# A change to a kernel

A Trainium2 kernel in raw Bass. Each change is traced through the code before it is run; then its result is given, and at the end why.

## The inputs

From the reference program:

~~~python
D_MODEL = 1024
BATCH = 1
SEQ = 1024
DEPTH = 1
DEC_BATCH = 8
DEC_SEQ = 4
PAST_LEN = 1024
PAGE_SIZE = 128
N_BRANCH = 4
BR_WIDTH = D_MODEL // 4
CHUNK = 128
A_GROUPS = 4
A_GDIM = BR_WIDTH // A_GROUPS
SC_WIDTH = 3
CF_WIDTH = 31
SB_HEADS = 4
SB_HDIM = BR_WIDTH // SB_HEADS
SB_BIAS_INIT = -6.0
Q_BLOCK = 128
D_FF = 2816
FFN_CONV = 3
PLE_DIM = 256
EPS = 1e-6
A_COLS = 2 * BR_WIDTH
B_COLS = 3 * BR_WIDTH
C_COLS = 2 * BR_WIDTH
D_COLS = 3 * BR_WIDTH
G_COLS = N_BRANCH * D_MODEL
IN_COLS = A_COLS + B_COLS + C_COLS + D_COLS + G_COLS
SPLITS = (A_COLS, A_COLS + B_COLS, A_COLS + B_COLS + C_COLS, A_COLS + B_COLS + C_COLS + D_COLS)
kernel_name = "hybrid_gated_branch_decoder_step"
~~~

The reference program's inputs, by name, type and shape:

~~~text
x_prompt: float32 [1, 1024, 1024]
x_sample: float32 [8, 4, 1024]
p_prompt: float32 [1, 1, 1024, 256]
p_sample: float32 [1, 8, 4, 256]
cache_k: float32 [1, 80, 128, 4, 64]
cache_v: float32 [1, 80, 128, 4, 64]
page_table: int32 [8, 8]
state_conv_b: float32 [1, 8, 2, 256]
state_conv_c: float32 [1, 8, 30, 256]
state_ffn_conv: float32 [1, 8, 2, 5632]
g_mix: float32 [1, 1024]
w_in: float32 [1, 1024, 6656]
ln_v_g: float32 [1, 256]
ln_v_b: float32 [1, 256]
w_sp: float32 [1, 4, 128, 128]
b_sp: float32 [1, 4, 128]
conv_b_w: float32 [1, 3, 256]
conv_c_w: float32 [1, 31, 256]
ln_c_g: float32 [1, 256]
ln_c_b: float32 [1, 256]
sb_bias: float32 [1, 4]
w_br: float32 [1, 4, 256, 1024]
w_o: float32 [1, 1024, 1024]
g_ffn: float32 [1, 1024]
w_up: float32 [1, 1024, 5632]
ffn_conv_w: float32 [1, 3, 5632]
w_down: float32 [1, 2816, 1024]
g_ple: float32 [1, 1024]
w_ple_gate: float32 [1, 1024, 1024]
w_ple: float32 [1, 256, 1024]
g_final: float32 [1024]
~~~

## The kernel

This version passes the check below. Parts that the changes do not touch are left out, as marked.

~~~python
from contextlib import ExitStack
import numpy as np
import concourse.bass as bass
from concourse import mybir
F32 = mybir.dt.float32
F32R = mybir.dt.float32r
I32 = mybir.dt.int32
ALU = mybir.AluOpType
ACT = mybir.ActivationFunctionType
P = 128
D_MODEL = 1024
KT = D_MODEL // P
# ... lines 13 to 15 left out
T = TP + NS
CH = T // 3
NCH = 3
# ... lines 19 to 23 left out
GROUPS = (5, 5, 4, 4, 4)
# ... lines 25 to 29 left out
N_MIX = 20
N_GATE = 32
# ... lines 32 to 44 left out
def hybrid_layer(nc, d):
# ... lines 46 to 49 left out
    with ctx:
# ... lines 51 to 73 left out
        g_cols = {n: small[:, 8 * i:8 * i + 8] for i, n in enumerate(("mix", "ffn", "ple", "final"))}
# ... lines 75 to 128 left out
        gate = at("gate", [P, NCH, CH], F32, Q0 + 66688)
        gate_late = at("gate_late", [P, NCH, CH], F32, Q0 + 33792)
# ... lines 131 to 137 left out
        p_lo = [at(f"p_lo{t}", [P, T], F32R, spare[t]) for t in range(2)]
        p_hi = [at(f"p_hi{t}", [P, T], F32R, spare[2 + t]) for t in range(2)]
# ... lines 140 to 146 left out
        w_in = [sem("w_in0"), sem("w_in1")]
        w_high = sem("w_high")
        w_split = sem("w_split")
# ... lines 150 to 155 left out
        a_full = sem("a_full")
# ... lines 157 to 194 left out
        g_used = sem("g_used")
        m_high = sem("m_high")
# ... lines 197 to 201 left out
        p_high, p_ready = sem("p_high"), sem("p_ready")
        phases = [("w_mix", 0, N_MIX, 1024), ("w_gate", 0, N_GATE, 1280), ("w_o", 0, KT, 1024)]
# ... lines 204 to 208 left out
        first_tile = []
        n_tiles = 0
        for _, _, n, _ in phases:
            first_tile.append(n_tiles)
# ... lines 213 to 215 left out
        for name, _, n, _ in phases:
            if name in ("w_mix", "w_up"):
                done_with.append((a_full, na))
# ... lines 219 to 223 left out
        def tokens(c):
            return slice(c * CH, (c + 1) * CH)
# ... lines 226 to 235 left out
        def normed_tiles(ph):
            return sum(n for name, _, n, _ in phases[:ph] if name in ("w_mix", "w_gate", "w_up"))
        def d_tiles(ph):
            return sum(n for name, _, n, _ in phases[:ph] if name not in ("w_mix", "w_up"))
        UP = [3 + 2 * g for g in range(len(GROUPS))]
        DOWN = [4 + 2 * g for g in range(len(GROUPS))]
        PLE = len(phases) - 1
# ... lines 243 to 253 left out
        def width(i):
            return slice(offset(i), QC) if i < NU else slice(0, P)
# ... lines 256 to 289 left out
        def _(sp):
            def weights(ph, p0=0, p1=None):
                name, t0, n, cols = phases[ph]
                b = first_tile[ph]
                p1 = n // 2 if p1 is None else p1
# ... lines 295 to 298 left out
                with sp.Fori(p0, p1) as p:
                    for j in range(2):
                        sp.wait_ge(w_split, p * 2 + (b + j - 1))
                        one(p, j)
            h = KT // 2
            sp.dma_start(X[:, :h, tokens(0)], d["x"][0, :, :h]).then_inc(x_in[0], 16)
            sp.dma_start(X[:, h:, tokens(0)], d["x"][0, :, h:]).then_inc(x_half_in, 16)
# ... lines 306 to 308 left out
            for j in range(2):
                sp.dma_start(X[:, :, tokens(1 + j)], d["x"][1 + j]).then_inc(x_in[1 + j], 16)
# ... lines 311 to 321 left out
            for n in range(8, 13):
                sp.wait_ge(w_split, n - 1)
# ... lines 324 to 332 left out
            for s in range(SLOTS):
                if s in tile_at:
                    n = tile_at[s]
                    sp.wait_ge(w_split, n - 1)
# ... lines 337 to 343 left out
            sp.wait_ge(g_used, 3 * 24)
# ... lines 345 to 349 left out
            for ph in range(2, PLE):
                weights(ph)
                if ph == UP[-1]:
                    sp.wait_ge(d_read, 3 * d_tiles(DOWN[-1]))
                    for t in range(2):
                        sp.dma_start(p_in[t][:], d["p"][:, t, :]).then_inc(p_land, 16)
            weights(PLE)
            for c in range(NCH):
                for h in range(2):
                    sp.wait_ge(n_t, 24 * 3 + 8 * c + 4 * h + 4)
                    t = slice(4 * h, 4 * h + 4)
                    sp.dma_start(d["y"][t, :, tokens(c)].rearrange("t p n -> p t n"),
                                 X[:, t, tokens(c)]).then_inc(out_y, 16)
            sp.wait_ge(out_y, 16 * 6)
        @block.gpsimd
        def _(pool):
            def lows(n, c):
                nt = norm_bufs[n][3]
                for t in range(KT):
# ... lines 369 to 372 left out
                    pool.tensor_tensor(h_lo[:, t, tokens(c)], nt[:, t % 4, :],
                                       h_hi[:, t, tokens(c)], ALU.subtract).then_inc(n_lo, 1)
            def split_tile(ph, p, j):
                cols, b = phases[ph][3], first_tile[ph]
                pool.wait_ge(w_in[j], p * 16 + 16 * (b // 2 + 1))
                raw, hi, lo = w_raw[:, j, 0:cols], w_hi[:, j, 0:cols], w_lo[:, j, 0:cols]
                pool.tensor_tensor(hi, raw, one_col.to_broadcast([P, cols]), ALU.mult
                                   ).then_inc(w_high, 1)
                pool.wait_ge(w_high, p * 2 + (b + j + 1))
                pool.tensor_tensor(lo, raw, hi, ALU.subtract).then_inc(w_split, 1)
            def split(ph, p0=0, p1=None, norm=None):
                p1 = phases[ph][2] // 2 if p1 is None else p1
                def one(p, j):
                    split_tile(ph, p, j)
                if p0 == 0:
                    for j in range(2):
                        if ph > 0:
                            s, first = done_with[ph - 1]
                            pool.wait_ge(s, 3 * (first + phases[ph - 1][2] - 1 + j))
                        one(0, j)
                        if norm is not None:
# ... lines 394 to 399 stand in the diff
                        pool.wait_ge(s, p * 6 + 3 * (first + j - 1))
                        one(p, j)
            pool.wait_ge(consts_in, 16 * 6)
            split(0, 0, 4, norm=0)
            for i in range(-1, NU + 2):
                j = i + 1
                if j < NU:
                    w = width(j)
                    pool.wait_ge(sp_high, j + 1)
                    pool.tensor_tensor(spl_lo[:, j % 3, w], spl[:, j % 3, w], spl_hi[:, j % 3, w],
                                       ALU.subtract).then_inc(sp_ready, 1)
                if chunk_done_by(i) is not None and chunk_done_by(i)[1] == NCH - 1:
                    n = chunk_done_by(i)[0] + 2
                    pool.wait_ge(a_full, 3 * (n - 1))
                    split_tile(0, n // 2, n % 2)
            pool.wait_ge(mixc_in, 16 * 5)
            pool.affine_select(out=wsp[:], in_=wsp[:], compare_op=ALU.is_ge, fill=0.0, base=0,
                               pattern=[[0, 4], [1, P]], channel_multiplier=-1
                               ).then_inc(tables_masked, 1)
            pool.affine_select(out=wss[:], in_=wss[:], compare_op=ALU.is_ge, fill=0.0, base=0,
                               pattern=[[0, 4], [1, NS]], channel_multiplier=-1
                               ).then_inc(tables_masked, 1)
            split(0, 6)
            for ph in range(1, len(phases)):
                split(ph, norm={UP[0]: 1, PLE: 2}.get(ph))
        @block.tensor
        def _(pe):
            def product(j, blocks, rhs_hi, rhs_lo, out, full):
                last = 3 * len(blocks) - 1
                m = 0
                for i, b in enumerate(blocks):
                    wh = w_hi[:, j, b * P:(b + 1) * P]
                    wl = w_lo[:, j, b * P:(b + 1) * P]
                    for w_, r_ in ((wh, rhs_hi(i)), (wh, rhs_lo(i)), (wl, rhs_hi(i))):
                        mm = pe.matmul(out, w_, r_, start=(m == 0), stop=(m == last))
                        m += 1
                mm.then_inc(full, 1)
            def norm_sum(n, c):
                m = NCH * n + c
                pe.wait_ge(n_add, adds(n, 8 * c + 7 if n == 0 else 21 + c))
                if m >= 2:
# ... lines 441 to 447 stand in the diff
                            norm_sum(0, c1)
                    if c == 0:
                        pe.wait_ge(w_split, p * 2 + (b + j + 1))
                    if norm is not None:
                        for t in (6, 7):
                            pe.wait_ge(*lows_done(KT * (NCH * norm + c) + t))
                    if norm != 0:
# ... lines 455 to 460 stand in the diff
                    n, c = 6 + v // NCH, v % NCH
                    if m == 0:
                        if c == 0:
                            pe.wait_ge(w_split, n + 1)
                        pe.wait_ge(a_read, 3 * n + c - 2)
                    blk, kind = divmod(m, 3)
                    w_ = (w_lo if kind == 2 else w_hi)[:, n % 2, blk * P:(blk + 1) * P]
                    r_ = (h_lo if kind == 1 else h_hi)[:, blk, tokens(c)]
# ... lines 469 to 476 stand in the diff
                        first(c)
                    product(j, blocks, lambda i: rhs_hi(i, c), lambda i: rhs_lo(i, c),
                            ps[:, 3 + c, 0:CH], d_full)
                    if norm is not None and c >= 1:
                        norm_sum(norm, c - 1)
                if norm is not None:
                    norm_sum(norm, NCH - 1)
            def transpose(src, n, bank):
                blk = n % 9
                w_ = P if blk < 8 else NS
                if n >= 2:
                    pe.wait_ge(tr_read, n - 1)
                for t in range(2):
                    mm = pe.transpose(ps[0:w_, bank, t * P:(t + 1) * P],
                                      src[:, t, blk * P:blk * P + w_], ident[:])
                mm.then_inc(tr_full, 1)
            pe.wait_ge(consts_in, 16 * 6)
            for n in range(6):
                a_tile(n // 2, n % 2, 0, n, norm=0 if n == 0 else None)
# ... lines 496 to 501 left out
            def scores(i):
# ... lines 503 to 507 left out
                if i < NU:
                    h, qc, kb = units[i]
                    r = slice(HD * (h % 2), HD * (h % 2) + HD)
                    kc = slice(kb * P, (kb + 1) * P)
                    qs = slice(qc * QC + offset(i), (qc + 1) * QC)
# ... lines 513 to 652 left out
            for n in range(18, 20):
                a_tile(n // 2, n % 2, 0, n)
            pe.wait_ge(o_read, chains_before(STEPS))
            pe.wait_ge(z_read, STEPS)
            def norm_of_c(m):
# ... lines 658 to 660 left out
                if m % 2 == 0:
                    pe.wait_ge(c_conv, 2)
                    for t in range(2):
                        mm = pe.matmul(ps[:, 6, 0:CH], mean256[:], cv[:, t, tokens(c)],
# ... lines 665 to 672 left out
            for br in range(4):
                s = br % 2
                pe.wait_ge(slot_ready, br + 1)
                def gate_and_branch(p, after=None):
                    for j in range(2):
                        a_tile(p, j, first_tile[1] + 8 * br, p * 2 + (N_MIX + 8 * br + j))
                        d_tile(j, p * 2 + (8 * br + j), (8, 9),
                               lambda i, c: slot_hi[:, s, i, tokens(c)],
                               lambda i, c: slot_lo[:, s, i, tokens(c)])
                        if after is not None:
                            after(p * 2 + j)
# ... lines 684 to 690 left out
                with pe.Fori(1 if br == 0 else 0, KT // 2) as p:
                    gate_and_branch(p)
            def o_tile(p, j, norm=None, first=None):
                pe.wait_ge(w_split, p * 2 + (first_tile[2] + j + 1))
                d_tile(j, p * 2 + (d_tiles(2) + j), range(8),
                       lambda i, c: h_hi[:, i, tokens(c)], lambda i, c: h_lo[:, i, tokens(c)],
                       norm, first)
            o_tile(0, 0, first=lambda c: pe.wait_ge(m_ready, c + 1))
            o_tile(0, 1)
            with pe.Fori(1, KT // 2 - 1) as p:
# ... lines 701 to 703 left out
            o_tile(KT // 2 - 1, 1, norm=1)
            for g, size in enumerate(GROUPS):
                if g == 0:
                    a_tile(0, 0, first_tile[UP[0]], normed_tiles(UP[0]), norm=1)
                    a_tile(0, 1, first_tile[UP[0]], normed_tiles(UP[0]) + 1)
                with pe.Fori(1 if g == 0 else 0, UPS[g]) as f:
                    for j in range(2):
                        a_tile(f, j, first_tile[UP[g]], f * 2 + (normed_tiles(UP[g]) + j))
                last = g == len(GROUPS) - 1
                where = hidden_slots(g)
                def down_tile(p, j, norm=None):
                    pe.wait_ge(w_split, p * 2 + (first_tile[DOWN[g]] + j + 1))
                    d_tile(j, p * 2 + (d_tiles(DOWN[g]) + j), range(size),
                           lambda i, c: hid_hi[:, where[i], tokens(c)],
                           lambda i, c: hid_lo[:, where[i], tokens(c)], norm)
                if last:
                    dn = d_tiles(DOWN[g])
                    pe.wait_ge(w_split, first_tile[DOWN[g]] + 1)
                    pe.wait_ge(hid_ready, FT - 1)
                    for half in range(2):
                        if half:
                            pe.wait_ge(hid_ready, FT)
                        for c in range(NCH):
                            if not half:
                                pe.wait_ge(d_read, dn * 3 + (c - 2))
                            for i in (range(size - 1, size) if half else range(size - 1)):
                                wh, wl = (w_[:, 0, i * P:(i + 1) * P] for w_ in (w_hi, w_lo))
                                hh, hl = (b[:, where[i], tokens(c)] for b in (hid_hi, hid_lo))
                                for n, (w_, r_) in enumerate(((wh, hh), (wh, hl), (wl, hh))):
                                    mm = pe.matmul(ps[:, 3 + c, 0:CH], w_, r_,
                                                   start=(i == 0 and n == 0),
                                                   stop=(half == 1 and n == 2))
                            if half:
                                mm.then_inc(d_full, 1)
                else:
                    pe.wait_ge(hid_ready, sum(GROUPS[:g + 1]))
                    down_tile(0, 0)
                down_tile(0, 1)
                with pe.Fori(1, KT // 2 - 1) as p:
                    down_tile(p, 0)
# ... lines 744 to 762 stand in the diff
                act.wait_ge(n_add, i + (27 * n + 1))
                act.activation(norm_bufs[n][0][:, c, :], x, ACT.Square).then_inc(n_sq, 1)
            def squares_of_tile(n, p, j, done, count, chunks=range(NCH)):
                for c in chunks:
                    act.wait_ge(done, p * 6 + (count + 3 * j + c + 1))
                    square(n, p * 6 + (3 * j + c), c,
                           X[:, bass.ds(p * 2 + j, 1), tokens(c)].rearrange("p a n -> p (a n)"))
            def root(n, c):
                m = NCH * n + c
                act.wait_ge(n_sum, m + 1)
                act.activation(norm_bufs[n][2][:, c, :], ps[:, 6 + m % 2, 0:CH], ACT.Sqrt,
                               bias=eps_col).then_inc(n_std, 1)
            def highs(n, c):
                for t in range(KT):
                    act.wait_ge(n_t, 8 * (NCH * n + c) + t + 1)
                    act.activation(h_hi[:, t, tokens(c)], norm_bufs[n][3][:, t % 4, :], ACT.Copy
                                   ).then_inc(n_hi, 1)
            def squares_and_norm(n, ph):
                count = 3 * d_tiles(ph)
                with act.Fori(0, KT // 2 - 1) as p:
                    for j in range(2):
                        squares_of_tile(n, p, j, d_read, count)
                p = KT // 2 - 1
                act.preload_act_table_set("sqrt_and_others")
                squares_of_tile(n, p, 0, d_read, count)
                squares_of_tile(n, p, 1, d_read, count, (0, 1))
                root(n, 0)
                highs(n, 0)
                squares_of_tile(n, p, 1, d_read, count, (2,))
                for c in (1, 2):
                    root(n, c)
                    highs(n, c)
            def evacuate_chunk(a, c, dst, func=ACT.Copy):
                act.wait_ge(a_full, a * 3 + (c + 1))
                act.activation(dst[:, tokens(c)], ps[:, c, 0:CH], func).then_inc(a_read, 1)
            def evacuate(a, dst, func=ACT.Copy, after=lambda c: None):
                for c in range(NCH):
                    evacuate_chunk(a, c, dst, func)
                    after(c)
            def evacuate_padded(a, dst, pad, after=lambda c: None):
                for c in range(NCH):
                    act.wait_ge(a_full, a * 3 + (c + 1))
# ... lines 805 to 811 left out
                    after(c)
            def squares_of_chunk(c):
                act.wait_ge(x_in[c], 16)
                for t in range(KT):
# ... lines 816 to 818 left out
                    square(0, i, i % 3, X[:, t, tokens(c)])
            act.preload_act_table_set("sqrt_and_others")
            squares_of_chunk(0)
            act.wait_ge(consts_in, 16 * 6)
            root(0, 0)
# ... lines 824 to 826 left out
            for c in (1, 2):
                root(0, c)
# ... lines 829 to 834 left out
            def softplus_part(i):
# ... lines 836 to 842 left out
                act.activation(out, out, ACT.Exp, scale=-1.0).then_inc(lch, 1)
# ... lines 844 to 852 left out
            act.preload_act_table_set("natural_log_exp_and_others")
            for i in range(-2, NU + 2):
# ... lines 855 to 858 left out
                if chunk_done_by(i) is not None:
# ... lines 860 to 864 left out
            def turn(n, c):
                s, second = divmod(3 * (n - 10) + c, 2)
                if not second and s <= N_PAGES:
                    act.preload_act_table_set("natural_log_exp_and_others")
                    softplus_part(NU + s)
                if second and 1 <= s <= N_PAGES + 1:
                    act.preload_act_table_set("natural_log_exp_and_others")
# ... lines 872 to 903 left out
            def gates(p, j, a, used, gate=gate, after=lambda c: None):
                for c in range(NCH):
                    act.wait_ge(a_full, p * 6 + ((a + j) * 3 + c + 1))
                    if not (isinstance(p, int) and p == 0 and used + j == 0):
                        act.wait_ge(g_used, p * 6 + ((used + j) * 3 + c - 2))
                    act.activation(gate[:, c, :], ps[:, c, 0:CH], ACT.Sigmoid).then_inc(a_read, 1)
                    after(c)
            act.wait_ge(out_va, 16)
            for br in range(4):
                if br == 2:
                    for m in range(KT):
                        gates(m // 2, m % 2, N_MIX + 16, 16)
                        c = m // 2
                        if c < NCH and m % 2 == 0:
                            act.wait_ge(c_cent, c + 1)
                            act.activation(csq[:], cv[:, :, tokens(c)], ACT.Square
# ... lines 920 to 923 left out
                                act.wait_ge(c_norm, c)
                            act.activation(cstd[:], ps[:, 7, 0:CH], ACT.Sqrt, bias=eps_col
                                           ).then_inc(c_std, 1)
                        if m == 2 * NCH - 1:
                            act.wait_ge(c_norm, NCH)
                            for t in range(2):
                                act.activation(cv[:, t, :], cv[:, t, :], ACT.Silu,
                                               scale=ln_c[:, t:t + 1], bias=ln_c[:, 2 + t:3 + t]
                                               ).then_inc(c_act, 1)
                    continue
                if br == 0:
                    for j in range(2):
                        gates(0, j, N_MIX, 0)
                with act.Fori(1 if br == 0 else 0, KT // 2 - (br == 3)) as p:
                    for j in range(2):
                        gates(p, j, N_MIX + 8 * br, 8 * br, gate_late if br == 3 else gate)
            gates(KT // 2 - 1, 0, N_MIX + 24, 24, gate_late)
            others, final = slice(0, KT - 1), KT - 1
            def high_of_others(c):
# ... lines 943 to 950 stand in the diff
            squares_and_norm(1, 2)
            def up_tile(f, j, a, tile):
                buf = up[:, j, :]
                act.wait_ge(up_used, f * 2 + (tile + j + 1))
                act.activation(sample_states(buf, 2), as_samples(
                    ffn_state[:, bass.ds(f * 2 + (tile + j), 1), :].rearrange("p a n -> p (a n)")),
                    ACT.Copy)
                evacuate_padded(f * 2 + (a + j), buf, 2)
            def hidden(f, g, tile, slot):
                up_tile(f, 0, normed_tiles(UP[g]), 2 * tile)
                up_tile(f, 1, normed_tiles(UP[g]), 2 * tile)
                act.wait_ge(up_used, f * 2 + (2 * tile + 3))
                act.activation(cu[:, 0, :], cu[:, 0, :], ACT.Silu).then_inc(ga_act, 1)
                act.wait_ge(prod_ready, f + (tile + 1))
                act.activation(hid_hi[:, bass.ds(slot, 1), 0:TP].rearrange("p a n -> p (a n)"),
                               cu[:, 1, 0:TP], ACT.Copy)
                act.activation(as_samples(hid_hi[:, bass.ds(slot, 1), TP:T]
                                          .rearrange("p a n -> p (a n)")),
                               cu[:, 1, TP:].rearrange("p (b t) -> p b t", b=NB)[:, :, 2:],
                               ACT.Copy).then_inc(hid_h, 1)
            f0 = 0
            for g in range(len(GROUPS)):
                own_tiles = sum(GROUPS[:g + 1]) - f0
                with act.Fori(0, own_tiles) as f:
                    hidden(f, g, f0, f)
                if g + 1 < len(GROUPS):
                    hidden(own_tiles, g, f0, AHEAD[g + 1])
                f0 += UPS[g]
            act.wait_ge(up_used, 2 * FT + 2)
            act.dma_start(d["ffn_last"], ffn_last[:]).then_inc(out_last, 16)
            act.wait_ge(p_land, 16 * 2)
# ... lines 982 to 994 stand in the diff
            chain = [0]
            def link(ins):
                ins.then_inc(dch, 1)
                chain[0] = chain[0] + 1
                dve.wait_ge(dch, chain[0])
            class Loop:
                def __init__(self, start, end, per):
                    self.start, self.end, self.per = start, end, per
                def __enter__(self):
                    self.before = chain[0]
                    self.loop = dve.Fori(self.start, self.end)
                    i = self.loop.__enter__()
                    chain[0] = (i - self.start) * self.per + self.before if self.start else \
                        i * self.per + self.before
                    return i
                def __exit__(self, *a):
                    self.loop.__exit__(*a)
                    chain[0] = self.before + (self.end - self.start) * self.per
            def clear_sums(n):
                dve.memset(norm_bufs[n][1][:], 0.0).then_inc(n_add, 3)
            def add_square(n, i, c, s):
                dve.wait_ge(n_sq, i + (24 * n + 1))
                dve.wait_ge(n_add, i + (27 * n + (3 if n == 0 else 1)))
                total = norm_bufs[n][1][:, c, :]
                dve.tensor_tensor(total, total, norm_bufs[n][0][:, s, :], ALU.add
                                  ).then_inc(n_add, 1)
            def scale(n, c, gains, last=False):
                m = NCH * n + c
                rstd = norm_bufs[n][2][:, c, :]
                dve.wait_ge(n_std, m + 1)
                link(dve.reciprocal(rstd, rstd))
                def low(t):
                    dve.wait_ge(n_hi, KT * m + t + 1)
                    dve.tensor_tensor(h_lo[:, t, tokens(c)], norm_bufs[n][3][:, t % 4, :],
                                      h_hi[:, t, tokens(c)], ALU.subtract).then_inc(n_lo_dve, 1)
                for t in range(KT):
                    i = KT * m + t
                    if not last and t - 2 in DVE_LOWS:
                        low(t - 2)
                    if not last and i >= 4:
                        dve.wait_ge(*lows_done(i - 4))
                    x = X[:, t, tokens(c)]
                    dve.scalar_tensor_tensor(out=x if last else norm_bufs[n][3][:, t % 4, :],
                                             in0=x, scalar=gains[:, t:t + 1], in1=rstd,
                                             op0=ALU.mult, op1=ALU.mult).then_inc(n_t, 1)
                if not last:
                    low(KT - 1)
            def add_chunk(ph, base, p, j, c):
                m = bass.ds(p * 2 + j, 1)
                dve.wait_ge(d_full, p * 6 + ((d_tiles(ph) + j) * 3 + c + 1))
                dve.tensor_tensor(X[:, m, tokens(c)].rearrange("p a n -> p (a n)"),
                                  base[:, m, tokens(c)].rearrange("p a n -> p (a n)"),
                                  ps[:, 3 + c, 0:CH], ALU.add).then_inc(d_read, 1)
            def add_tiles(n, ph, gains, base=X):
                nd = d_tiles(ph)
                def add(p, j, c):
                    add_chunk(ph, base, p, j, c)
                def tile(p, j):
                    for c in range(NCH):
                        add(p, j, c)
                    if n is not None:
                        for c in range(NCH):
                            add_square(n, p * 6 + (3 * j + c), c, c)
                if n is None:
                    tile(0, 1)
                with dve.Fori(n is None, KT // 2 - (n is not None)) as p:
                    tile(p, 0)
                    tile(p, 1)
                if n is None:
# ... lines 1064 to 1067 left out
                for c in range(2):
                    add(p, 1, c)
                    add_square(n, p * 6 + 3 + c, c, c)
                dve.wait_ge(d_read, 3 * (nd + KT) - 1)
                scale(n, 0, gains)
                add(p, 1, 2)
                add_square(n, p * 6 + 5, 2, 2)
                dve.wait_ge(d_read, 3 * (nd + KT))
                scale(n, 1, gains)
                scale(n, 2, gains)
            clear_sums(0)
            dve.wait_ge(consts_in, 16 * 6)
            for c in range(NCH):
                for t in range(KT):
                    i = KT * c + t
                    add_square(0, i, c, i % 3)
                if c == 0:
                    scale(0, 0, g_cols["mix"])
            scale(0, 1, g_cols["mix"])
            scale(0, 2, g_cols["mix"])
            dve.wait_ge(att_in, 16 * 6)
            link(dve.memset(qbd[:], 0.0))
            for hp in range(2):
                dve.wait_ge(a_read, 3 * (hp + 1))
                for h2 in range(2):
                    r = slice(64 * h2, 64 * h2 + 64)
# ... lines 1094 to 1151 left out
            def output(i):
                dve.wait_ge(pv_done, i + 1)
                if i < NU:
                    h, qc, _ = units[i]
                    r = slice(HD * (h % 2), HD * (h % 2) + HD)
                    dve.tensor_copy(q[r, h // 2, qc * QC:(qc + 1) * QC], ps[r, 7, :]
                                    ).then_inc(o_read, 1)
                else:
                    for hp in range(2):
                        for h2 in range(2):
                            r = slice(64 * h2, 64 * h2 + 64)
# ... lines 1163 to 1194 left out
            def mixed(m):
                dve.wait_ge(mix_full, m + 1)
                if m < 4:
                    t, half = m // 2, m % 2
                    part = slice(half * 512, (half + 1) * 512)
# ... lines 1200 to 1217 left out
            for x in range(3 * 8):
# ... lines 1219 to 1233 left out
                    dve.wait_ge(tr_full, x + 9)
                    link(dve.tensor_copy(va_block(blk), ps[0:rows, 4 + 2 * (x % 2), 0:W]))
                    dve.bn_stats(stat[0:rows, blk, 0:6], va_block(blk)).then_inc(tr_read, 1)
                    dve.wait_ge(tr_read, x + 9)
                    dve.bn_aggr(stat[0:rows, blk, 6:8], stat[0:rows, blk, 0:6]
                                ).then_inc(va_stat, 1)
                if x == 8:
                    dve.wait_ge(states_in, 16 * 4)
                    times_side(11, pb[:, 0, :], 2, 0)
                if x == 13:
                    dve.wait_ge(mixc_in, 16 * 5)
                    dve.wait_ge(va_std, 1)
                    for blk in range(9):
                        normed_block(blk)
                    times_side(13, pb[:, 1, :], 2, 1)
                if 14 <= x < 19:
                    if x == 14:
                        dve.wait_ge(va_act, 2)
                    mixed(x - 14)
# ... lines 1253 to 1261 stand in the diff
                    dve.tensor_tensor(g, g, ps[:, 3 + c, 0:CH], ALU.mult).then_inc(d_read, 1)
                    x = X[:, m, tokens(c)].rearrange("p a n -> p (a n)")
                    dve.wait_ge(d_read, p * 6 + ((dn + j) * 3 + c + 1))
                    if first:
                        dve.tensor_copy(x, g).then_inc(g_used, 1)
                    else:
                        dve.tensor_tensor(x, x, g, ALU.add).then_inc(g_used, 1)
            def taps(src, out_w, w, k0, k1):
                out = acc[:, 0:out_w]
                for i in range(k0, k1):
                    x = src[:, i:i + out_w]
                    if i == 0:
                        link(dve.tensor_scalar(out, x, w[:, 0:1], None, ALU.mult))
                    else:
                        link(dve.scalar_tensor_tensor(out=out, in0=x, scalar=w[:, i:i + 1], in1=out,
                                                      op0=ALU.mult, op1=ALU.add))
            def conv_b(t):
                def run():
                    n = LB - 2
# ... lines 1281 to 1311 left out
            for br in range(4):
                a, dn = N_MIX + 8 * br, 8 * br
                if br < 2:
                    for m in range(KT):
                        merge(m // 2, m % 2, a, dn, br == 0)
                        steps[8 * br + m]()
                elif br == 2:
                    for m in range(KT):
                        merge(m // 2, m % 2, a, dn, False)
                        c = m // 2
                        if c < NCH and m % 2 == 0:
                            dve.wait_ge(c_mean, c + 1)
                            for t in range(2):
                                ins = dve.tensor_tensor(cv[:, t, tokens(c)], cv[:, t, tokens(c)],
                                                        ps[:, 6, 0:CH], ALU.subtract)
                            ins.then_inc(c_cent, 1)
                            dve.wait_ge(c_cent, c + 1)
                        elif c < NCH:
                            dve.wait_ge(c_std, c + 1)
                            link(dve.reciprocal(cstd[:], cstd[:]))
                            for t in range(2):
                                ins = dve.tensor_tensor(cv[:, t, tokens(c)], cv[:, t, tokens(c)],
                                                        cstd[:], ALU.mult)
                            ins.then_inc(c_norm, 1)
                            dve.wait_ge(c_norm, c + 1)
                        elif m == 2 * NCH:
                            dve.wait_ge(c_act, 2)
                            into_slot(1, cv[:])
                else:
                    with dve.Fori(0, KT // 2 - 1) as p:
                        for j in range(2):
                            merge(p, j, a, dn, False, gate_late)
                    merge(KT // 2 - 1, 0, a, dn, False, gate_late)
# ... lines 1345 to 1356 stand in the diff
            dve.wait_ge(x2_in, 16 * KT)
            add_tiles(1, 2, g_cols["ffn"], x_again)
            for t in (6, 7):
                dve.wait_ge(*lows_done(KT * (2 * NCH - 1) + t))
            dve.memset(up[:, 0, 0:2], 0.0).then_inc(up_used, 1)
            dve.memset(up[:, 1, 0:2], 0.0).then_inc(up_used, 1)
            def convolve(f, j, a, tile):
                one = bass.ds(f * 2 + (tile + j), 1)
                dve.wait_ge(a_read, f * 6 + (a + j) * 3 + 3)
                n = LB - 2
                out, x = cu[:, j, :], up[:, j, :]
                w = ffn_w[:, one, :].rearrange("p a n -> p (a n)")
                dve.tensor_copy(ffn_last[:, one, :].rearrange("p a (b t) -> p (a b) t", t=2),
                                last_cols(x, 2))
                link(dve.tensor_scalar(out, x[:, 0:n], w[:, 0:1], None, ALU.mult))
                link(dve.scalar_tensor_tensor(out=out, in0=x[:, 1:1 + n], scalar=w[:, 1:2], in1=out,
                                              op0=ALU.mult, op1=ALU.add))
                dve.scalar_tensor_tensor(out=out, in0=x[:, 2:2 + n], scalar=w[:, 2:3], in1=out,
                                         op0=ALU.mult, op1=ALU.add).then_inc(up_used, 1)
            def hidden(f, g, tile, slot, between=lambda c: None):
                convolve(f, 0, normed_tiles(UP[g]), 2 * tile)
                convolve(f, 1, normed_tiles(UP[g]), 2 * tile)
# ... lines 1379 to 1392 left out
                    cu[:, 1, TP:].rearrange("p (b t) -> p b t", b=NB)[:, :, 2:],
                    as_samples(hid_hi[:, one, TP:T].rearrange("p a n -> p (a n)")),
                    ALU.subtract).then_inc(hid_ready, 1)
                between(2)
            f0 = 0
            for g in range(len(GROUPS)):
                last = g == len(GROUPS) - 1
                own_tiles = sum(GROUPS[:g + 1]) - f0
                with Loop(0, own_tiles, 4) as f:
                    hidden(f, g, f0, f)
                if not last:
                    hidden(own_tiles, g, f0, AHEAD[g + 1],
                           lambda c: add_chunk(DOWN[g], X, 0, 0, c))
                f0 += UPS[g]
                if last:
                    dve.wait_ge(hid_ready, FT)
                    clear_sums(2)
                    dve.wait_ge(p_high, 2)
                    for t in range(2):
                        dve.tensor_tensor(p_lo[t][:], p_in[t][:], p_hi[t][:], ALU.subtract
# ... lines 1413 to 1426 stand in the diff
def feature_major(a, n):
    return a.reshape(-1, n, P).transpose(2, 1, 0)
def layout(i):
    f = np.float32
    w_in, w_br, w_up, w_down = i["w_in"][0], i["w_br"][0], i["w_up"][0], i["w_down"][0]
    a0, b0, c0, d0, g0 = 0, 512, 1280, 1792, 2560
    mix = [(d0, 6), (a0 + 256, 2), (a0, 2)]
    mix += [(b0 + 256, 1), (b0 + 512, 1), (b0 + 384, 1), (b0 + 640, 1)]
    mix += [(c0, 1), (c0 + 256, 1), (c0 + 128, 1), (c0 + 384, 1), (b0, 2)]
    w_mix = np.concatenate([tiles(w_in, o, o + n * P) for o, n in mix])
    gates = []
    for br in (3, 0, 1, 2):
        o = g0 + br * D_MODEL
        gates.append(np.concatenate([tiles(w_in, o, o + D_MODEL), tiles(w_br[br], 0, D_MODEL)], axis=2))
    w_upt = np.stack([tiles(w_up, 0, D_FF), tiles(w_up, D_FF, 2 * D_FF)], axis=1)
    downs = np.zeros((len(GROUPS) * KT, P, max(GROUPS), P), f)
    f0 = 0
    for n, g in enumerate(GROUPS):
        downs[n * KT:(n + 1) * KT, :, :g] = tiles(w_down[f0 * P:(f0 + g) * P], 0, D_MODEL)
        f0 += g
# ... lines 1447 to 1483 left out
    out = dict(
# ... lines 1485 to 1494 left out
        w_mix=flat(w_mix), w_gate=flat(np.concatenate(gates)), w_o=flat(tiles(i["w_o"][0], 0, D_MODEL)),
# ... lines 1496 to 1524 left out
~~~

## The check

Each version is built for the chip and then run in the instruction-level simulator with its race detector on. The run must end, and the outputs must be finite and agree with the reference within bounds. A version can fail by a data race, a semaphore race, a deadlock, NaN or inf, wrong values, a read of memory that it has not written, or a refusal by the build. The simulator fills memory that was never written with NaN and refuses most reads of bytes that still belong to an earlier tile.

## Change 1, to the kernel above

~~~diff
--- before.py
+++ after.py
@@ -394,6 +394,8 @@
                             for c in ((0, 1), (2,))[j]:
                                 lows(norm, c)
                     p0 = 1
+                    if ph == PLE:
+                        pool.wait_ge(a_full, 3 * (normed_tiles(PLE) + 1))
                 s, first = done_with[ph]
                 with pool.Fori(p0, p1) as p:
                     for j in range(2):
@@ -441,7 +443,7 @@
                     pe.wait_ge(n_std, m - 1)
                 pe.matmul(ps[:, 6 + m % 2, 0:CH], mean1024[:], norm_bufs[n][1][:, c, :],
                           start=True, stop=True).then_inc(n_sum, 1)
-            def a_tile(p, j, b, a, norm=None):
+            def a_tile(p, j, b, a, norm=None, after=lambda c: None):
                 for c in range(NCH):
                     if norm == 0 and c < 2:
                         for c1 in ((0,), (1, 2))[c]:
@@ -455,6 +457,7 @@
                         pe.wait_ge(a_read, a * 3 + (c - 2))
                     product(j, range(8), lambda i: h_hi[:, i, tokens(c)],
                             lambda i: h_lo[:, i, tokens(c)], ps[:, c, 0:CH], a_full)
+                    after(c)
             def mix_part(g0, g1):
                 for g in range(g0, g1):
                     v, m = divmod(g, MM)
@@ -469,8 +472,8 @@
                     mm = pe.matmul(ps[:, c, 0:CH], w_, r_, start=(m == 0), stop=(m == MM - 1))
                     if m == MM - 1:
                         mm.then_inc(a_full, 1)
-            def d_tile(j, dn, blocks, rhs_hi, rhs_lo, norm=None, first=None):
-                for c in range(NCH):
+            def d_tile(j, dn, blocks, rhs_hi, rhs_lo, norm=None, first=None, chunks=range(NCH)):
+                for c in chunks:
                     if not (isinstance(dn, int) and dn == 0):
                         pe.wait_ge(d_read, dn * 3 + (c - 2))
                     if first is not None:
@@ -744,19 +747,30 @@
                     down_tile(p, 1)
                 down_tile(KT // 2 - 1, 0)
                 down_tile(KT // 2 - 1, 1, norm=2 if last else None)
-            def embedding_tile(p, j, norm=None):
-                a_tile(p, j, first_tile[PLE], p * 2 + (normed_tiles(PLE) + j), norm)
-                if norm is not None:
-                    pe.wait_ge(p_ready, 2)
+            def embedded(p, j, chunks=range(NCH)):
                 d_tile(j, p * 2 + (d_tiles(PLE) + j), (8, 9),
-                       lambda i, c: p_hi[i][:, tokens(c)], lambda i, c: p_lo[i][:, tokens(c)])
-            embedding_tile(0, 0, norm=2)
-            embedding_tile(0, 1)
-            with pe.Fori(1, KT // 2) as p:
-                embedding_tile(p, 0)
-                embedding_tile(p, 1)
-            for c in range(NCH):
-                norm_sum(3, c)
+                       lambda i, c: p_hi[i][:, tokens(c)], lambda i, c: p_lo[i][:, tokens(c)],
+                       chunks=chunks)
+            def gate_tile(p, j, norm=None, after=lambda c: None):
+                a_tile(p, j, first_tile[PLE], p * 2 + (normed_tiles(PLE) + j), norm, after)
+            pe.wait_ge(p_ready, 2)
+            pe.wait_ge(w_split, first_tile[PLE] + 1)
+            embedded(0, 0)
+            gate_tile(0, 0, norm=2)
+            gate_tile(0, 1)
+            embedded(0, 1)
+            with pe.Fori(1, KT // 2 - 1) as p:
+                for j in range(2):
+                    gate_tile(p, j)
+                    embedded(p, j)
+            gate_tile(KT // 2 - 1, 0)
+            embedded(KT // 2 - 1, 0)
+            def finish(c):
+                embedded(KT // 2 - 1, 1, (c,))
+                if c >= 1:
+                    norm_sum(3, c - 1)
+            gate_tile(KT // 2 - 1, 1, after=finish)
+            norm_sum(3, NCH - 1)
         @block.scalar
         def _(act):
             def square(n, i, c, x):
@@ -943,8 +957,11 @@
                 act.wait_ge(g_used, 3 * (N_GATE - 1))
                 act.activation(h_hi[:, others, tokens(c)], X[:, others, tokens(c)], ACT.Copy
                                ).then_inc(m_high, 1)
-            gates(KT // 2 - 1, 1, N_MIX + 24, 24, gate_late, high_of_others)
+            gates(KT // 2 - 1, 1, N_MIX + 24, 24, gate_late,
+                  lambda c: high_of_others(c) if c < 2 else None)
             for c in range(NCH):
+                if c == 2:
+                    high_of_others(c)
                 act.wait_ge(g_used, 3 * (N_GATE - 1) + c + 1)
                 act.activation(h_hi[:, final, tokens(c)], X[:, final, tokens(c)], ACT.Copy
                                ).then_inc(m_high, 1)
@@ -982,13 +999,19 @@
             for t in range(2):
                 act.activation(p_hi[t][:], p_in[t][:], ACT.Copy).then_inc(p_high, 1)
             squares_and_norm(2, DOWN[-1])
-            with act.Fori(0, KT // 2) as p:
-                for j in range(2):
-                    gates(p, j, normed_tiles(PLE), N_GATE, gate_late)
-                    squares_of_tile(3, p, j, g_used, 3 * N_GATE)
-            act.preload_act_table_set("sqrt_and_others")
-            for c in range(NCH):
-                root(3, c)
+            def gate_and_squares(p, j):
+                gates(p, j, normed_tiles(PLE), N_GATE, gate_late)
+                squares_of_tile(3, p, j, g_used, 3 * N_GATE)
+            with act.Fori(0, KT // 2 - 1) as p:
+                gate_and_squares(p, 0)
+                gate_and_squares(p, 1)
+            gate_and_squares(KT // 2 - 1, 0)
+            def finish(c):
+                squares_of_tile(3, KT // 2 - 1, 1, g_used, 3 * N_GATE, (c,))
+                if c >= 1:
+                    root(3, c - 1)
+            gates(KT // 2 - 1, 1, normed_tiles(PLE), N_GATE, gate_late, finish)
+            root(3, NCH - 1)
             act.wait_ge(out_last, 16)
         @block.vector
         def _(dve):
@@ -1253,9 +1276,9 @@
                 if x == 19:
                     times_side(15, pcv[:, 0, :], CW - 1, 0)
             times_side(17, pcv[:, 1, :], CW - 1, 1)
-            def merge(p, j, a, dn, first, gate=gate):
+            def merge(p, j, a, dn, first, gate=gate, chunks=range(NCH)):
                 m = bass.ds(p * 2 + j, 1)
-                for c in range(NCH):
+                for c in chunks:
                     dve.wait_ge(a_read, p * 6 + ((a + j) * 3 + c + 1))
                     dve.wait_ge(d_full, p * 6 + ((dn + j) * 3 + c + 1))
                     g = gate[:, c, :]
@@ -1345,12 +1368,15 @@
             def low_of(tiles, c):
                 return dve.tensor_tensor(h_lo[:, tiles, tokens(c)], X[:, tiles, tokens(c)],
                                          h_hi[:, tiles, tokens(c)], ALU.subtract)
-            for c in range(NCH):
+            for c in range(2):
                 dve.wait_ge(m_high, c + 1)
                 low_of(slice(0, KT - 1), c)
             merge(KT // 2 - 1, 1, N_MIX + 24, 24, False, gate_late)
             for c in range(NCH):
-                dve.wait_ge(m_high, NCH + c + 1)
+                if c == 2:
+                    dve.wait_ge(m_high, 5)
+                    low_of(slice(0, KT - 1), c)
+                dve.wait_ge(m_high, (3, 4, 6)[c])
                 low_of(KT - 1, c).then_inc(m_ready, 1)
             dve.wait_ge(m_ready, NCH)
             clear_sums(1)
@@ -1413,14 +1439,20 @@
                                           ).then_inc(p_ready, 1)
                 add_tiles(2 if last else None, DOWN[g], g_cols["ple"])
             clear_sums(3)
-            with dve.Fori(0, KT // 2) as p:
-                for j in range(2):
-                    merge(p, j, normed_tiles(PLE), d_tiles(PLE), False, gate_late)
-                    for c in range(NCH):
-                        add_square(3, p * 6 + (3 * j + c), c, c)
+            def merge_and_add(p, j, chunks=range(NCH)):
+                merge(p, j, normed_tiles(PLE), d_tiles(PLE), False, gate_late, chunks)
+                for c in chunks:
+                    add_square(3, p * 6 + (3 * j + c), c, c)
+            with dve.Fori(0, KT // 2 - 1) as p:
+                merge_and_add(p, 0)
+                merge_and_add(p, 1)
+            merge_and_add(KT // 2 - 1, 0)
+            for c in range(NCH):
+                merge_and_add(KT // 2 - 1, 1, (c,))
+                if c >= 1:
+                    scale(3, c - 1, g_cols["final"], last=True)
             dve.wait_ge(g_used, 3 * (N_GATE + KT))
-            for c in range(NCH):
-                scale(3, c, g_cols["final"], last=True)
+            scale(3, NCH - 1, g_cols["final"], last=True)
 def tiles(w, n0, n1):
     kt = w.shape[0] // P
     return w[:, n0:n1].reshape(kt, P, (n1 - n0) // P, P).transpose(2, 1, 0, 3)
~~~

### Trace

1. Hunks in order.
- Pool `split`: extra `a_full` wait when `ph == PLE`, before its loop.
- PE `a_tile`: gains `after(c)`.
- PE `d_tile`: gains `chunks`.
- PE embedding phase: `embedded(0, 0)` moves ahead of the first gate tile, the last tile is interleaved by chunk with `norm_sum(3, c - 1)`; banks 0-2, 3-5, 6-7; `p_ready`, `w_split`, `d_full`, `a_full`.
- ACT branch 3 end: `high_of_others(2)` moves; `m_high` order changes.
- ACT tail: last tile by chunk, `root(3, c - 1)` inside, one preload removed.
- DVE `merge`: gains `chunks`.
- DVE lows: `m_high` thresholds become 3, 4, 5, 6.
- DVE tail: `scale(3, c - 1)` between merges of the last tile.

2. Weight reuse in the last phase. The Pool loop waits `done_with[ph]`. The loop that fills it is partly left out, but only `w_mix`/`w_up` are shown with `a_full`, so PLE goes by d tiles. At p=1, j=0 the wait is 6 + 3*(first-1) = 3*(first+1): `embedded(0, 0)` complete. That tile is now issued before `gate_tile(0, 0)`, which still reads `w_hi[:, 0]`. Could slot 0 be overwritten under the gate tile? The added `pool.wait_ge(a_full, 3 * (normed_tiles(PLE) + 1))` requires all three chunks of gate tile 0. At j=1 the wait is for d tile 1, issued after gate tile 1; tiles 2 to 7 also run gate before embedding. Closed.

3. Can that new wait hang? Before it the Pool has done `one(0, 0)`, lows of chunks 0 and 1, `one(0, 1)` and lows of chunk 2. Of the Pool, gate tile 0 needs exactly those lows and `w_split` at first_tile+1. Nothing it needs comes later on the Pool queue.

4. The early `embedded(0, 0)`. Its weights: `pe.wait_ge(w_split, first_tile[PLE] + 1)`, with one increment per tile, so slot 0 holds PLE tile 0. Its moving operands: `p_lo` is announced by `p_ready`, incremented by DVE after `p_high` 2 and before `add_tiles` of the last group. Does DVE need PE to get there? It needs `hid_ready` FT, which precedes the down tiles PE has already issued, so no cycle. Its banks: chunk c waits `d_read >= 3*dn + c - 2`, that is, the last down tile's chunk c read out. All of `norm_sum(2, ...)` comes before it in PE order, so DVE's norm 2 does not depend on it. Its early `d_full` increments only raise the count past down tiles that are already complete.

5. Middle tiles. PE order is e0, g0, g1, e1, then p=1,2 giving g2,e2 to g5,e5, then g6, e6. ACT and DVE loops cover p=0..2, tiles 0-5, then tile 6, then tile 7. Counts such as `p * 6 + (3 * j + c)` give 18 to 20 for tile 6 and 21 to 23 for tile 7, unchanged. e1 waits for tile 0 merges, which need g0's sigmoid and e0, both earlier on PE.

6. Tail deadlock question. Trip c=0: PE issues gate chunk 0 then embedding chunk 0; ACT runs sigmoid 0, then waits `g_used` for merge 0; DVE merges once `a_read` and `d_full` arrive, then waits `n_sq`. ACT squares, DVE adds. Trip c=1: PE does gate 1, embedding 1, then `norm_sum(3, 0)`, which needs add index 21, already possible. ACT does sigmoid 1, square 1, then `root(3, 0)`, needing that sum. DVE does merge 1, add 1, then `scale(3, 0)`, needing `n_std`. Trip c=2 repeats with chunk 1; after it PE, ACT and DVE finish chunk 2 in the same order. Every wait points to an instruction that does not follow its waiter in the chain.

7. Does the early scale race? It overwrites `X[:, 0..7, tokens(0)]` after merge wrote tile 7 chunk 0 on the same engine, and the Trainium skill warns that same-engine read-after-write needs a semaphore. The old `g_used` wait for all tiles now stands only before the last scale. For chunk 0, `n_std` 10 follows `n_sum` 10, which follows the `n_add` for index 21, which follows the `n_sq` for that index, which ACT gave after waiting `g_used` of that merge. The same chain puts ACT's X reads before the overwrite. The output DMA waits `n_t` 72 + 8c + 4h + 4, still ascending by chunk, and later DVE work touches other token columns.

8. Banks 6 and 7 for m = 9, 10, 11 are 7, 6, 7. `pe.wait_ge(n_std, m - 1)` for m=11 requires 10, so root of m=9 has read bank 7. That root is issued in ACT trip c=1, before it is needed.

9. Does the removed preload break Sqrt between Sigmoids? The Trainium skill says the compiler back end puts a table load before every activation that needs one; the br == 2 code also alternates Sigmoid and Sqrt. This costs time only.

10. `m_high` order. ACT now increments: others 0 (1), others 1 (2), final 0 (3), final 1 (4), others 2 (5), final 2 (6). DVE waits 1, 2, then 3, 4, then 5 and 6. They match. Old sigmoid chunk 2 came before `high_of_others(2)`; it still does, so its `a_full` wait puts the overwrite of `h_hi` chunk 2 after the PE's read. Final 0 waits `g_used` 94 from merge (3,1), which DVE reaches after `m_high` 2: no cycle. `m_ready` 3 follows the low of others 2 on DVE's in-order queue.

11. Chunk 2 of X tiles 0-6 is read at the new place. The next writers of X are `add_tiles(1, 2, ...)`, after DVE's own `m_ready` 3, hence after `m_high` 6. Other users of `m_high` in left-out lines cannot be judged.

12. Live ranges. `root(3, 0)` now writes `norm_bufs[3][2]` while `gate_late`, `p_hi` and `p_lo` are live for chunks 1 and 2. The addresses of `norm_bufs` are left out, so an overlap can be neither shown nor excluded. No printed line points to one.

13. Weighing. The riskiest new access is the Pool's refill of weight slot 0 after the reordered first tile, and the added `a_full` wait closes it. Next is the early in-place scale, closed by the `n_std` chain. The remaining doubt is the unprinted placement of the norm buffers. The forecast is that the version passes.

Verdict before the run: it passes the check (chance of passing: 83 in 100).

### Result

The version passed the check.

## Why change 1 passed

A near version failed with a data race:

~~~text
RaceCondition: Single-core race (core 0)
WRITE(w_hi_50) without proper synchronization with prior op READ(w_hi_50) which is PE instruction #10334, but this WRITE is only synchronized with PE instructions through #10308.
Prior Instruction I-9705 :  PE Matmult out=[dt.float32@ps_set+512:[[4096, 128], [1, 352]]] in=[dt.float32r@h_lo_53_set+352:[[8448, 128], [1, 352]], dt.float32r@w_hi_50_set:[[2560, 128], [1, 128]]] start_tensor_calc=False stop_tensor_calc=False tile_size=(128, 128) tile_position=(0, 0) 
[cut]
~~~

From that version to this one:

~~~diff
--- before.py
+++ after.py
@@ -395,4 +395,6 @@
                                 lows(norm, c)
                     p0 = 1
+                    if ph == PLE:
+                        pool.wait_ge(a_full, 3 * (normed_tiles(PLE) + 1))
                 s, first = done_with[ph]
                 with pool.Fori(p0, p1) as p:
~~~

The weak place is weight slot 0 in the last phase. `embedded(0, 0)` now precedes `gate_tile(0, 0)`, and both read `w_hi[:, 0]`. The Pool loop's first trip waits for 6 + 3*(first - 1) = 3*(first + 1), which by its count is d tile 0; the line that chooses the semaphore for this phase is not printed. Before the change, `embedding_tile` issued the gate tile first, so the d tile's count covered both. After the reorder it covers only the embedding.

The added `pool.wait_ge(a_full, 3 * (normed_tiles(PLE) + 1))` makes the Pool wait for all three chunks of gate tile 0 before refilling the slot.

The near version lacks exactly these two lines. Its message names a write of `w_hi_50` against a PE matmul that reads `w_hi_50` at offset 0, reads `h_lo` at 352 (chunk 1) and writes `ps` at 512 (bank 1): the second product of chunk 1 of a gate tile. The write was ordered only through #10308. A gate chunk has 24 matmuls, so 10308 + 24 + 2 = 10334, which fits #10308 being the last matmul of `embedded(0, 0)` (likely).

The deciding rule comes from the code and the message: a semaphore orders only the reads before its increment.

The trace in hindsight. The forecast was right. Step 2 decided it: it recomputed the Pool wait as 3*(first + 1), saw that this count ends with `embedded(0, 0)` while gate tile 0 still reads slot 0, and closed the gap with the added `a_full` wait. Step 12 says too much: before `root(3, 0)` ACT has waited for the `g_used` of tile 7's chunk 1 merge, so chunk 1 of `gate_late`, `p_hi` and `p_lo` is already dead there and only chunk 2 is still to be used. The forecast did not rest on that. Step 2 rested on the left-out choice of semaphore for this phase; the near version's message supports it. Step 12 left open where the norm buffers lie, and steps 10 and 11 rested on printed users of `m_high`; the pass settles both for the simulator. Step 9's table loads on a chip: not run.

To carry over. When two readers of one buffer slot swap order on an engine, check whether the refill waits on the count of the reader that is now last, since the old single wait may cover only the first.
